# A change to a kernel

A Trainium2 kernel in Tile. Each change is traced through the code before it is run; then its result is given, and at the end why.

## The inputs

From the reference program:

~~~python
D_MODEL = 2048
BATCH = 1
SEQ = 256
DEPTH = 1
CHUNK = 64
MEM_LEN = 256
D_MIX = D_MODEL
D_POOL = D_MIX // 2
POOL_WINDOWS = (2, 4, 8, 16)
N_POOL_GROUPS = len(POOL_WINDOWS)
POOL_GROUP = D_POOL // N_POOL_GROUPS
D_GLA = D_MIX - D_POOL
GLA_HEADS = 4
GLA_DV = D_GLA // GLA_HEADS
GLA_DK = GLA_DV // 2
D_GLA_K = GLA_HEADS * GLA_DK
GLA_GATE_RANK = 16
GLA_GATE_TEMP = 16.0
XATTN_HEADS = 4
XATTN_HEAD_DIM = D_MODEL // XATTN_HEADS
D_FF = ((8 * D_MODEL // 3 + 255) // 256) * 256
RMS_EPS = 1e-6
IN_SPLITS = (D_POOL,
             D_POOL + D_GLA_K,
             D_POOL + 2 * D_GLA_K,
             D_POOL + 2 * D_GLA_K + D_GLA,
             D_POOL + 2 * D_GLA_K + 2 * D_GLA)
IN_COLS = D_POOL + 2 * D_GLA_K + 2 * D_GLA + GLA_GATE_RANK
kernel_name = "hymba_pool_gla_macaron_memxattn"
_drawn_inputs = setup_inputs
def setup_inputs(seed: int = 0) -> dict:
    key = jax.random.key(seed)
    ks = jax.random.split(key, 32)
    def dense(k, shape, fan_in):
        return jax.random.normal(k, shape, jnp.float32) * (fan_in ** -0.5)
    def gain(k, shape):
        return 1.0 + 0.02 * jax.random.normal(k, shape, jnp.float32)
    L = DEPTH
    return {
        "x": jax.random.normal(ks[0], (BATCH, SEQ, D_MODEL), jnp.float32),
        "mem": jax.random.normal(ks[1], (BATCH, MEM_LEN, D_MODEL), jnp.float32),
        "ffn1_norm": gain(ks[2], (L, D_MODEL)),
        "ffn1_w_gate": dense(ks[3], (L, D_MODEL, D_FF), D_MODEL),
        "ffn1_w_up": dense(ks[4], (L, D_MODEL, D_FF), D_MODEL),
        "ffn1_w_down": dense(ks[5], (L, D_FF, D_MODEL), D_FF),
        "mix_norm": gain(ks[6], (L, D_MODEL)),
        "w_in": dense(ks[7], (L, D_MODEL, IN_COLS), D_MODEL),
        "pool_w": dense(ks[8], (L, N_POOL_GROUPS, POOL_GROUP, POOL_GROUP), POOL_GROUP),
        "pool_scale": 1.0 + 0.1 * jax.random.normal(ks[9], (L, D_POOL), jnp.float32),
        "gla_w_a2": dense(ks[10], (L, GLA_GATE_RANK, D_GLA_K), GLA_GATE_RANK),
        "gla_b_a": 0.1 * jax.random.normal(ks[11], (L, D_GLA_K), jnp.float32),
        "gla_head_norm": gain(ks[12], (L, D_GLA)),
        "w_out": dense(ks[13], (L, D_MIX, D_MODEL), D_MIX),
        "xattn_norm": gain(ks[14], (L, D_MODEL)),
        "mem_norm": gain(ks[15], (L, D_MODEL)),
        "xattn_w_q": dense(ks[16], (L, D_MODEL, D_MODEL), D_MODEL),
        "xattn_w_kv": dense(ks[17], (L, D_MODEL, 2 * D_MODEL), D_MODEL),
        "xattn_w_o": dense(ks[18], (L, D_MODEL, D_MODEL), D_MODEL),
        "ffn2_norm": gain(ks[19], (L, D_MODEL)),
        "ffn2_w_gate": dense(ks[20], (L, D_MODEL, D_FF), D_MODEL),
        "ffn2_w_up": dense(ks[21], (L, D_MODEL, D_FF), D_MODEL),
        "ffn2_w_down": dense(ks[22], (L, D_FF, D_MODEL), D_FF),
        "final_norm": gain(ks[23], (D_MODEL,)),
    }
def setup_inputs(seed=0):
    import zlib
    import numpy as np
    out = dict(_drawn_inputs(seed))
    spreads = {}
    factors = {'ffn1_norm': 5.649,
     'mix_norm': 3.272,
     'gla_b_a': 3.692,
     'gla_head_norm': 8.0,
     'xattn_norm': 8.0,
     'mem_norm': 8.0,
     'ffn2_norm': 21.445,
     'final_norm': 8.263}
    for name, (base, spread) in spreads.items():
        noise = np.random.default_rng([zlib.crc32(name.encode()), seed]).standard_normal(out[name].shape)
        drawn = base * np.exp(spread * noise) if base else spread * noise
        out[name] = __import__('jax').numpy.asarray(drawn.astype(out[name].dtype))
    for name, factor in factors.items():
        out[name] = (out[name] * factor).astype(out[name].dtype)
    return out
~~~

## The kernel

This version passes the check below. Parts that the changes do not touch are left out, as marked.

~~~python
from contextlib import ExitStack
import concourse.bass as bass
import concourse.tile as tile
from concourse import mybir
from concourse.masks import make_identity
F32 = mybir.dt.float32
F32R = mybir.dt.float32r
AF = mybir.ActivationFunctionType
ALU = mybir.AluOpType
AX = mybir.AxisListType
PSUM = bass.MemoryType.PSUM
P = 128
D = 2048
S = 256
M = 256
FF = 5632
KT = D // P
NB = 512
# ... lines 19 to 21 left out
DV = 256
# ... lines 23 to 27 left out
class Stream:
    AHEAD = 2
    RAW = 3
    FIRST = 4
    def __init__(self):
        self.items = []
        self.units = []
        self.pending = []
        self.behind = set()
# ... lines 37 to 40 left out
    def op(self, f, after=0):
        self.pending.append((after, f))
        self._flush()
    def unit(self, load, f, split=None):
        self.items.append((len(self.units), f))
        self.units.append((load, split))
# ... lines 47 to 50 left out
    def emit(self, load, split):
        done, w, late = -1, {}, []
        for at, (u, f) in enumerate(self.items):
# ... lines 54 to 56 left out
            ahead = min(u, 1) if u < self.FIRST else self.AHEAD
            if u in self.behind:
                ahead = 1
            until = min(u + ahead, len(self.units) - 1)
            while done < until:
                done += 1
                shared = done == until and self.clump_behind(at)
                while late:
                    late.pop(0)()
                w[done], rest = split(done, self.units[done][1], shared)
                def finish(done=done, rest=rest):
                    if rest:
                        rest()
                    if done + self.RAW < len(self.units):
# ... lines 71 to 75 left out
            f(*w.pop(u))
def build(ctx, tc, I, out):
    nc = tc.nc
    st = Stream()
    head = ctx.enter_context(tc.tile_pool(name="head", bufs=1))
    main = ctx.enter_context(tc.tile_pool(name="main", bufs=1))
    wpool = ctx.enter_context(tc.tile_pool(name="wpool", bufs=1))
    const = ctx.enter_context(tc.tile_pool(name="const", bufs=1))
    tmp = ctx.enter_context(tc.tile_pool(name="tmp", bufs=1))
    psum = ctx.enter_context(tc.tile_pool(name="psum", bufs=4, space=PSUM))
    scope = {"stack": None}
    def open_scope(name, shared=None):
        def f():
            scope["shared"] = shared or {}
            scope["stack"] = ExitStack()
            scope["pool"] = scope["stack"].enter_context(
                tc.tile_pool(name=name, bufs=1, reuse_waits="tile")
            )
        return f
    def shared_tile(tag, n, dt, name, bufs):
# ... lines 96 to 101 stand in the diff
        return scope["pool"].tile([P, size], dt, tag=tag, name=name, bufs=bufs)[:, :n]
    def close_scope():
        scope["stack"].close()
        scope["stack"] = None
    def ptile(name):
        return psum.tile([P, 2, NB], F32, tag="ps", name=name)
    def four(ps):
        return ps.rearrange("p a (b c) -> p (a b) c", c=S)
    cnt = [0]
    def uid(s):
        cnt[0] += 1
        return f"{s}{cnt[0]}"
    def ctile():
        return scope["pool"].tile([P, 2, S], F32, tag="c", name=uid("c"), bufs=2)
    def ttile():
        return shared_tile("t", 2 * S, F32, uid("t"), 3).rearrange("p (a b) -> p a b", a=2)
    LINE = 32
    def whole_lines(pool, shape, dt, tag, name, bufs=1):
# ... lines 120 to 122 left out
        t = pool.tile([shape[0], -(-n // LINE) * LINE], dt, tag=tag, name=name, bufs=bufs)[:, :n]
# ... lines 124 to 141 left out
    sums = ctl("sums", [P, 2])
    chain = ctl("chain", [P, 2, 8])
    dram = ctx.enter_context(tc.tile_pool(name="dram", bufs=1, space=bass.MemoryType.DRAM))
    X = [dram.tile([S, 2 * NB], F32, tag=f"X{b}", name=f"X{b}") for b in range(2)]
    xs = main.tile([P, KT, 2, S], F32R, tag="xs", name="xs")
    ys = main.tile([P, KT, 2, S], F32R, tag="ys", name="ys")
# ... lines 148 to 157 left out
    def rsqrt(dst, sums, n, w):
        v, r = chain[:, 0, :w], chain[:, 1, :w]
        nc.vector.tensor_scalar(
            out=v, in0=sums, scalar1=0.25 / n, scalar2=0.25 * EPS, op0=ALU.mult, op1=ALU.add
# ... lines 162 to 172 left out
    def diagonal(col):
        d = scope["pool"].tile([P, P], F32, tag="diag", name=uid("diag"), bufs=2)
# ... lines 175 to 189 left out
                dst[:, kt + j, 0, :], v[:, j, :], AF.Copy, scale=gcol(gain + kt + j)
            )
        for j in range(4):
            lo = low_scaled(dst, kt + j, v[:, j, :], gcol(gain + kt + j))
        return hi, lo
    latest = {}
    def in_turn(engine, f):
        if engine in latest:
            with tc.issue_after(latest[engine].ins):
                latest[engine] = f()
        else:
            latest[engine] = f()
    def behind_weights(f):
        with tc.issue_after(latest["vector"].ins), tc.issue_after(latest["scalar"].ins):
            return f()
    def among_weights(f):
        scalar, vector = behind_weights(f)
# ... lines 207 to 212 stand in the diff
            out=lo, in0=src, in1=f32(hi), op=ALU.subtract
        ))
    def split(hi, lo, src):
        high = nc.scalar.copy(hi, src)
        return high, nc.vector.tensor_tensor(out=lo, in0=src, in1=f32(hi), op=ALU.subtract)
    def split_pair(dst, kt, src):
        split(dst[:, kt : kt + 2, 0, :], dst[:, kt : kt + 2, 1, :], src)
    def row_squares(src, c):
        for h in range(2):
            j = tmp.tile([P, S], mybir.dt.bfloat16, tag="q", name=uid("q"))
            nc.scalar.activation(j, src[h], AF.Square, accum_out=ss[:, h, c : c + 1])
    diag, rows = {}, {}
    def finish_norm(n, spread_too=True):
        nc.vector.tensor_reduce(out=sums, in_=ss[:, :, :n], axis=AX.X, op=ALU.add)
        done = rsqrt(Rcol, sums, D, 2)
        if spread_too:
            diag["R"] = [diagonal(Rcol[:, t : t + 1]) for t in range(2)]
        return done
    def spread_norm():
# ... lines 232 to 234 left out
        R = rows["R"] = scope["pool"].tile([P, S], F32, tag="R", name=uid("R"))
        nc.vector.tensor_copy(R, ps[:, 0, :S])
    def joined(ps, dst, scale=None, first=False):
        c = ctile()
        nc.scalar.copy(c, ps[:, :, S:])
        add = nc.vector.tensor_tensor(out=dst, in0=ps[:, :, :S], in1=c, op=ALU.add)
        if first:
            latest["vector"] = add
        if scale is not None:
            nc.vector.tensor_tensor(out=dst, in0=dst, in1=bc(scale), op=ALU.mult)
    def block_a(srcs, act, evict, delays=(0, 1)):
        n_k = 4 * len(srcs)
        held = {}
        def unit(gi):
            def fn(wh, wl):
                if gi == 0:
                    held["ps"] = [ptile(uid("pa")) for _ in range(2)]
                wh, wl = (w.rearrange("p (k n) -> p k n", n=NB) for w in (wh, wl))
                for kk in range(4):
                    k = 4 * gi + kk
                    last = k == n_k - 1
                    a = act[:, k]
                    for n in range(4):
                        ps = held["ps"][n // 2][:, n % 2, :]
                        cols = slice(n * P, (n + 1) * P)
                        parts = [(ps, wh[:, kk, cols], a.rearrange("p a b -> p (a b)")),
                                 (ps[:, S:], wl[:, kk, cols], a[:, 0, :])]
                        if last:
                            parts.reverse()
                        for i, (o, w, x) in enumerate(parts):
                            nc.tensor.matmul(
                                o, w, x, start=k == 0 and i == 0, stop=last and i == 1
# ... lines 267 to 272 left out
    def products(ps, act, k, h, wh, wl, first, last):
        tok = slice(h * P, (h + 1) * P)
        parts = [(act[:, k, 0, tok], wh), (act[:, k, 0, tok], wl), (act[:, k, 1, tok], wh)]
        for i, (a, w) in enumerate(parts):
            latest["product"] = nc.tensor.matmul(
                ps, a, w, start=first and i == 0, stop=last and i == 2
            )
    def block_t(srcs, act, evict, delays=(0, 0), amid=None):
        n_k = 2 * len(srcs)
        held = {}
        def unit(gi):
            def fn(wh, wl):
                if gi == 0:
                    held["ps"] = [ptile(uid("pt")) for _ in range(2)]
                wh, wl = (w.rearrange("p (k j n) -> p k j n", j=2, n=NB) for w in (wh, wl))
                quarters = [(j, kk) for j in range(2) for kk in range(2)]
                if amid is not None and gi == 0:
                    quarters.sort(key=lambda q: q[1])
                for n, (j, kk) in enumerate(quarters):
                    if amid is not None and n == (1 if gi else 3):
                        amid(gi)
                    k = 2 * gi + kk
                    for h in range(2):
                        products(held["ps"][j][:, h, :], act, k, h, wh[:, kk, j], wl[:, kk, j],
                                 k == 0, k == n_k - 1)
            return fn
        for gi, src in enumerate(srcs):
# ... lines 300 to 305 stand in the diff
        def __init__(self, name, act, pairs, over, room, where=None):
            self.name, self.act, self.pairs, self.over = name, act, pairs, over
            self.room, self.where, self.own = room, where or {}, where is None
        def make(self, g):
            act, i = self.act, self.pairs.index(g)
            n = 3 if self.over else 4
            if self.own and (i == 0 or i >= self.room):
                room, tag = (self.room, self.name) if i == 0 else (1, f"{self.name}{i}")
                t = scope["pool"].tile([P, room * 6 * P], F32R, tag=tag, name=uid(tag))
                held = min(len(self.pairs), self.room) if i == 0 else 1
                t = t[:, : held * 2 * n * P].rearrange("p (g a n s) -> p g a n s", a=2, n=n, s=P)
                self.where.update({i + k: t[:, k] for k in range(held)})
            own = self.where[i]
            a, k = jtile(), slice(2 * g, 2 * g + 2)
            nc.vector.tensor_tensor(
                out=a.rearrange("p (k s) -> p k s", k=2), in0=f32(act[:, k, 0, :]),
                in1=f32(act[:, k, 1, :]), op=ALU.add,
            )
            a = a.rearrange("p (n s) -> p n s", n=4)
            p11, p21, p12, p22 = (a[:, m] for m in range(4))
            nc.vector.tensor_tensor(out=p11, in0=p11, in1=p21, op=ALU.subtract)
            nc.vector.tensor_tensor(out=p21, in0=p22, in1=p21, op=ALU.subtract)
            nc.vector.scalar_tensor_tensor(
                out=p22, in0=p11, scalar=-1.0, in1=p22, op0=ALU.mult, op1=ALU.subtract
            )
            added = nc.vector.tensor_tensor(out=p12, in0=p12, in1=p22, op=ALU.add)
            split(own[:, 0], own[:, 1], a[:, 4 - n :])
            if self.over:
                split(act[:, 2 * g, 0, P:], act[:, 2 * g, 1, P:], p11)
            return None, added
        def parts(self, g):
            i, n = self.pairs.index(g), 3 if self.over else 4
            t = [[self.where[i][:, p, m] for p in range(2)] for m in range(n)]
            return [[self.act[:, 2 * g, p, P:] for p in range(2)]] + t if self.over else t
    SHARE = 768
    def low_parts(lo, src, hi, shared):
        n = lo.shape[1] - (SHARE if shared else 0)
        in_turn("vector", lambda: nc.vector.tensor_tensor(
            out=lo[:, :n], in0=src[:, :n], in1=f32(hi[:, :n]), op=ALU.subtract
        ))
        if shared:
            rest = nc.gpsimd.tensor_tensor(
                out=lo[:, n:], in0=src[:, n:], in1=f32(hi[:, n:]), op=ALU.subtract
            )
            tc.add_manual_dep(
                rest.ins, latest["vector"].ins.name,
                mybir.DependencyInfo(mybir.DependencyClass.Sync, mybir.DependencyReason.DATA),
                reason="between VectorE's sums",
            )
# ... lines 355 to 375 stand in the diff
        low_parts(tl, t, th, shared)
        return [[x.rearrange("p (b n) -> p b n", n=NB) for x in (th, tl, rh, rl)]], None
    def seven(banks, act, sums, g, fresh, ends, weights, order):
        th, tl, rh, rl = weights
        k0, k1, lo, hi = 2 * g, 2 * g + 1, slice(0, P), slice(P, S)
        a11, a12, a22 = ([act[:, k, p, t] for p in range(2)] for k, t in ((k0, lo), (k1, lo), (k1, hi)))
        s3, n1, n4, s2 = sums.parts(g)
        table = {
            "P1": (a11, rh[:, 0], rl[:, 0]), "P3": (n4, rh[:, 1], rl[:, 1]),
            "P2": (a12, rh[:, 2], rl[:, 2]), "P5": (n1, th[:, 0], tl[:, 0]),
            "P7": (s3, th[:, 1], tl[:, 1]), "P6": (s2, th[:, 2], tl[:, 2]),
            "P4": (a22, th[:, 3], tl[:, 3]),
        }
        for n in order:
            (a, b), wh, wl = table[n]
            for j, (x, w) in enumerate(((a, wh), (a, wl), (b, wh))):
                nc.tensor.matmul(
                    banks[n], x, w, start=n in fresh and j == 0, stop=n in ends and j == 2
                )
    def parts_tile():
        return scope["pool"].tile([P, 4, NB], F32, tag="sg", name=uid("sg"), bufs=2)
    def block_s(srcs, act, sums, order, evict, merge=None, sevens=None, late=0, home=parts_tile,
                more=False, amid=None, behind=None):
        sevens = [g for g in order if g in (sevens or sums.pairs)]
        held, seen = {"banks": {}}, set()
# ... lines 401 to 412 left out
        def unit_s(g):
            def fn(weights):
                if g == sevens[0]:
# ... lines 416 to 418 left out
                seen.update(fresh)
                ends = ("P1", "P5", "P6", "P7") if g == sevens[-1] else ()
# ... lines 421 to 426 left out
                seven(held["banks"], act, sums, g, fresh, ends, weights, order)
            return fn
        def unit_p(g):
            def fn(wh, wl):
                open_whole()
                wh, wl = (w.rearrange("p (k j n) -> p k j n", j=2, n=NB) for w in (wh, wl))
                def half(j):
                    for h in range(2):
                        n = names[j, h]
                        for kk in range(2):
                            products(held["banks"][n], act, 2 * g + kk, h, wh[:, kk, j],
                                     wl[:, kk, j], n not in seen and kk == 0,
                                     g == order[-1] and kk == 1 and (not more or j == h == 1))
                        seen.add(n)
                before = behind and behind.get(order.index(g))
                with ExitStack() as stack:
                    for j in (1, 0):
                        if before and j == before[0]:
                            stack.enter_context(tc.issue_after(before[1]().ins))
                        half(j)
            return fn
        def combine():
            e = held["e"] = home()
# ... lines 450 to 455 left out
            last = nc.vector.tensor_tensor(out=e[:, 3], in0=b[:, 1], in1=e[:, 1], op=ALU.add)
            if merge is not None:
                merge(e[:, 2:4], e[:, 0:2])
            return None, last
        def join(j):
# ... lines 461 to 464 left out
            among_weights(lambda: (None, nc.vector.tensor_tensor(
# ... lines 466 to 468 left out
        for at, g in enumerate(order):
            if g in sevens:
                st.unit(srcs[g], unit_s(g), split_seven)
                if g == sevens[-1]:
                    st.op(combine if merge else clump(lambda: among_weights(combine)), late)
            else:
                st.unit(srcs[g], unit_p(g))
            if at in (amid or {}):
                amid[at]()
# ... lines 478 to 480 left out
    def block_b(srcs, act, evict, delay=0):
        n_k = 4 * len(srcs)
        held = {}
        def unit(gi):
            def fn(wh, wl):
                if gi == 0:
                    held["ps"] = ptile(uid("pb"))
                wh, wl = (w.rearrange("p (k n) -> p k n", n=NB) for w in (wh, wl))
                for kk in range(4):
                    k = 4 * gi + kk
                    for h in range(2):
                        products(held["ps"][:, h, :], act, k, h, wh[:, kk], wl[:, kk],
# ... lines 493 to 501 left out
    def wblock(w, n0, k0=0, nk=KT):
        def src(k):
            return lambda raw: wload(raw.rearrange("p (k n) -> p k n", n=NB), w, k, 4, n0)
        return [src(k0 + k) for k in range(0, nk, 4)]
    loaded = []
    def wwide(w, n0, k0=0, nk=KT):
        def src(k):
            def load(raw):
                raw = raw.rearrange("p (k n) -> p k n", n=2 * NB)
                if len(loaded) < 3:
                    for kk in range(2):
                        parts = (0, NB) if not loaded else (0,)
                        for c in parts:
                            n = 2 * NB // len(parts)
                            wload(raw[:, kk : kk + 1, c : c + n], w, k + kk, 1, n0 + c, n)
                else:
                    wload(raw, w, k, 2, n0, 2 * NB)
                next(first_loads, None)
                loaded.append(1)
            return load
        return [src(k0 + k) for k in range(0, nk, 2)]
    def wtwo(wa, wb, n0, k0=0, nk=KT):
        def src(k):
            def load(raw):
                raw = raw.rearrange("p (k j n) -> p k j n", j=2, n=NB)
                for j, w in enumerate((wa, wb)):
                    wload(raw[:, :, j, :], w, k, 2, n0)
            return load
        return [src(k0 + k) for k in range(0, nk, 2)]
    def gain_columns(names, queue):
        t = rows["gain"] = scope["pool"].tile([P, P], F32, tag="gain", name=uid("gain"), bufs=2)
        if len(names) > 1:
            nc.gpsimd.memset(t, 0.0)
        for name, at, n in names:
            queue.dma_start(t[at : at + n, :], I[name].rearrange("o (k p) -> (o k) p", p=P))
    def turn_gains(lo, hi):
# ... lines 538 to 541 left out
        if lo == 0:
            latest["vector"] = copied
    xrows = {}
    def x_tile(b):
        xrows[b] = scope["pool"].tile([P, 2, 2 * NB], F32, tag="sg", name=uid("x"), bufs=2)
# ... lines 547 to 551 left out
        at = (c % 4) * S
# ... lines 553 to 564 left out
    def x_chunk(c):
# ... lines 566 to 572 left out
        for j in range(2):
            rows["parts", c, j] = split_scaled(xs, k + j, v[:, j, :], gcol(G_FFN1 + k + j))
        if c:
            latest["scalar"], latest["vector"] = rows["parts", c, 1]
# ... lines 577 to 580 left out
    def x_squares(c):
        with tc.issue_after(rows["parts", c, 1][0].ins):
# ... lines 583 to 599 left out
    def residual(scale, b, last=1):
        def evict(j, ps):
# ... lines 602 to 605 left out
            if j == last:
# ... lines 607 to 624 left out
    def fold(c, gain):
# ... lines 626 to 632 left out
        def parts():
            return split_four(xs, 4 * c, v, gain)
        among_weights(parts) if c >= 2 else parts()
        for h in range(2):
            q = tmp.tile([P, NB], F32, tag="j", name=uid("j"))
            nc.scalar.activation(q, x[:, h], AF.Square, accum_out=ss[:, h, c : c + 1])
    class IntoX:
        def __init__(self, pairs, after, orders, sevens, over=True, room=2, folds=(1, 1, 1, 1)):
            self.sums, self.folds = Sums("ye", ys, pairs, over, room), folds
            self.after, self.orders, self.sevens = after, orders, sevens
        def make_sums(self, after=None):
            for g, n in zip(self.sums.pairs, after or self.after):
                st.op(lambda g=g: among_weights(lambda: self.sums.make(g)), n)
    WHOLE = IntoX((0, 4), (2, 5), ((1, 2, 3, 5, 0, 6, 4, 7), (1, 2, 0, 3, 4, 5, 6, 7)),
                  ((0, 4), (0, 4)))
    MIXED = IntoX((0, 4), (1, 4), ((1, 2, 3, 6, 0, 5, 4, 7), (1, 2, 3, 0, 4, 5, 6, 7)),
                  ((0, 4), (0, 4)), room=2, folds=(1, 1, 2, 2))
    OUTPUT = IntoX((0, 4, 6), (0, 4, 9), ((1, 2, 3, 5, 0, 6, 4, 7), (1, 2, 0, 3, 4, 5, 6, 7)),
                   ((0, 4), (0, 4, 6)), room=3, folds=(1, 1, 2, 2))
# ... lines 652 to 658 stand in the diff
            if way.sevens[b]:
                block_s(cols, act, way.sums, way.orders[b], residual(scale, b, 0),
# ... lines 661 to 671 stand in the diff
    PAIRS, ORDER = (0, 2, 4, 6), (0, 1, 2, 3, 4, 6, 5, 7)
    CLEAR = 7
    def ffn(wg, wu, wd, down, amid=None, end=None):
        gate = {}
        x_sums = Sums("xe", xs, PAIRS, True, 4)
        def hidden():
            e = scope["pool"].tile([P, 4, NB], F32, tag="sg", name=uid("sg"), bufs=2)
            return {0: e[:, 2:4], 1: e[:, 0:2]}
        def ev_gate(j, c, fresh):
            if fresh and fresh == 1 + j:
                gate["new"] = hidden()
            g = gate["new"][j] if fresh else c
            gate[j] = g
            for h in range(2):
                nc.scalar.activation(g[:, h, :], c[:, h, :], AF.Silu, scale=Rcol[:, h : h + 1])
        def late_up(held, j, c):
            behind_weights(lambda: ev_up(j, c, held))
        def ev_up(j, c, held=gate):
# ... lines 690 to 695 left out
        def turn(g, k, queued=False):
            v = rows_turned(g)
            parts = lambda: split(ys[:, k : k + 4, 0, :], ys[:, k : k + 4, 1, :], v)
            among_weights(parts) if queued else parts()
        for i, g in enumerate(PAIRS):
            st.op(lambda g=g: among_weights(lambda: x_sums.make(g)), (2, 4, 6, 8)[i])
        for lo, n in FF_PARTS:
            whole = n == KT // 4
            for b in range(0, n - 1, 2):
                n0 = (lo + b) * NB
                if lo == b == 0:
                    block_t(wwide(wg, n0), xs, lambda j, ps: ev_gate(j, ps, 1), amid=amid)
                else:
                    block_s(wwide(wg, n0), xs, x_sums, ORDER, lambda j, c: ev_gate(j, c, 0))
                held, up = {}, {}
                into_down = whole and b
                if into_down:
                    st.behind.add(len(st.units) - 1)
                block_s(wwide(wu, n0), xs, x_sums, ORDER, up.__setitem__, late=1)
                st.op(lambda held=held: held.update(gate))
# ... lines 716 to 724 left out
            if n % 2:
# ... lines 726 to 731 left out
                block_s(wtwo(wu, wg, (lo + n - 1) * NB), xs, x_sums, ORDER, both)
# ... lines 733 to 737 left out
    st.op(lambda: spare_transposes(4))
    for c in range(8):
        st.op(lambda c=c: x_squares(c), min(c + 1, 6))
    def first_factor():
        nc.scalar.activation(chain[:, 1, 0:2], invc[:, 0:2], AF.Sqrt)
        done = finish_norm(8, False)
        return nc.scalar.activation(sums, Rcol, AF.Silu), done
    st.op(lambda: among_weights(first_factor), 6)
    st.op(more_gains, 14)
    st.op(lambda: turn_gains(G_MIX, G_END), 35)
    def in_ys(i):
        t = ys[:, 2 * i : 2 * i + 2].rearrange("p k a s -> p (k a s)")
        return t.rearrange("p (a n s) -> p a n s", a=2, n=4)
    qk_sums = Sums("qe", xs, (1, 3, 5), False, 3, {0: in_ys(6), 1: in_ys(7), 2: in_ys(5)})
    def down_first(wd, k0, nk, last, way):
        way.make_sums()
        if last:
# ... lines 755 to 766 stand in the diff
        t = whole_lines(scope["pool"], shape, F32, tag or name, uid(name), bufs)
        mix[name] = t
        return t
    def mixer_constants():
        keep = mt("keep", [P, S])
        nc.gpsimd.memset(keep, 1.0)
        for c in range(S // CH):
            nc.gpsimd.memset(keep[:, c * CH : c * CH + 1], 0.0)
        wa2 = mt("wa2", [32, H * DK])
        for i in range(2):
            nc.sync.dma_start(wa2[16 * i : 16 * i + 16, :], I["gla_w_a2"][0])
    st.op(mixer_constants, 2)
    def pair_of_m4():
        mt("m4", [P, 8 * S])
    def m4(i):
        return mix["m4"][:, 4 * S * i : 4 * S * (i + 1)]
    def as_four(t):
# ... lines 784 to 798 left out
    def means(g):
# ... lines 800 to 816 left out
        split_pair(ys, POOLED[g], src[:, :, PAD:])
    def load_pool(raw):
        nc.sync.dma_start(
            raw.rearrange("p (g t d) -> p g t d", g=4, t=2),
            I["pool_w"][0].rearrange("g (t p) d -> p g t d", p=P),
        )
    def pool_unit(wh, wl):
        wh, wl = (w.rearrange("p (g t d) -> p g t d", g=4, t=2) for w in (wh, wl))
        for at, g in enumerate((1, 2, 3, 0)):
# ... lines 826 to 828 left out
            for dt in range(2):
                parts = [(w, ct, a) for ct in range(2) for w, a in ((wh, 0), (wl, 0), (wh, 1))]
                for n, (w, ct, a) in enumerate(parts):
                    nc.tensor.matmul(
                        ps[:, dt, :], w[:, g, ct, dt * P : (dt + 1) * P],
                        ys[:, POOLED[g] + ct, a, :], start=n == 0, stop=n == 5,
                    )
            mix["pp", g] = ps
    def pool_out(g):
        for dt in range(2):
            last = split_scaled(ys, 2 * g + dt, mix["pp", g][:, dt, :], gcol(G_PS + 2 * g + dt))
        return last
    def load_a(raw):
        nc.sync.dma_start(
            raw[:, : KT * 16].rearrange("p (k c) -> p k c", c=16),
            w_in[:, 8 * NB :].rearrange("(k p) c -> p k c", p=P),
        )
    def split_a(w, raw):
        src = raw[:, : KT * 16].rearrange("p (k c) -> p k c", c=16)
# ... lines 848 to 850 left out
    def a_unit(w):
        ps = mix["pa"] = ptile(uid("pa"))
        w = w.rearrange("p (k c) -> p k c", c=P)
        for k in range(KT):
            nc.tensor.matmul(
                ps[:, 0, :], w[:, k, :], xs[:, k].rearrange("p a b -> p (a b)"),
# ... lines 857 to 865 left out
    def decay_logits():
        v = four(ptile(uid("pz")))
        for h in range(H):
            last = nc.tensor.matmul(
# ... lines 870 to 872 left out
        z, e = (as_four(m4(i)) for i in range(2))
# ... lines 874 to 878 left out
        return last
    def decay():
# ... lines 881 to 894 left out
        latest["vector"] = nc.vector.tensor_tensor(
# ... lines 896 to 909 left out
    def ev_qk(j, c):
# ... lines 911 to 922 left out
    def wide_home(tag="v"):
        t = mt("rows", [P, 4 * LINES if tag == "kq" else 4 * NB], tag)
        return t[:, : 4 * NB].rearrange("p (a n) -> p a n", a=4)
    def v_home():
        mix["v"] = wide_home()
        return mix["v"]
    def kq_home():
        return wide_home("kq")
# ... lines 931 to 934 left out
        j, at = divmod(col, NB)
# ... lines 936 to 943 left out
    def queries(h):
# ... lines 945 to 947 left out
        QD = mix["QD", h] = m4(h % 2)
        at = QD_AT
# ... lines 950 to 958 left out
        q, kd, QD, at = mix["q"][:, h, :], mix["k"][:, h, :], mix["QD", h], QD_AT
# ... lines 960 to 970 left out
    def attend(h):
# ... lines 972 to 981 left out
        if h % 2 == 0:
            if h == 0:
                pair_of_m4()
            mix["oz", h // 2] = as_four(m4(h // 2))
# ... lines 986 to 993 left out
    def head_norms():
# ... lines 995 to 1002 left out
        among_weights(lambda: (None, rsqrt(mix["r"], pn[:, 0, : 2 * H], DV, 2 * H)))
        nc.scalar.activation(mt("warm", [P, 2 * H]), mix["r"], AF.Silu)
    def ev_g(j, c):
        for t in range(2):
            nc.scalar.activation(c[:, t, :], c[:, t, :], AF.Silu, scale=Rcol[:, t : t + 1])
            for i in range(2):
                of = c[:, t, i * DV : (i + 1) * DV]
                at = 2 * (2 * j + i) + t
                nc.scalar.activation(of, of, AF.Copy, scale=mix["r"][:, at : at + 1])
        mix["gate", j] = c
    def gate(b):
        v = rows_turned(mix["gate", b])
        mix["turned", b] = rows["turned"]
        for p in range(2):
            h, t = 2 * b + p, ttile()
            for vt in range(2):
                nc.vector.scalar_tensor_tensor(
                    out=t[:, vt, :], in0=mix["oz", b][:, 2 * p + vt, :],
                    scalar=gcol(G_HN + 2 * h + vt), in1=v[:, 2 * p + vt, :],
                    op0=ALU.mult, op1=ALU.mult,
                )
            split_pair(ys, 8 + 2 * h, t)
    ORDER_IN = (0, 2, 4, 1, 5, 3, 6, 7)
    st.op(query_rows, 3)
# ... lines 1027 to 1037 stand in the diff
        head_squares(h)
    def scores_of(*hs):
        for h in hs:
            st.op(lambda h=h: scores(h))
# ... lines 1042 to 1047 stand in the diff
    for f, h, after in (
        (queries, 2, 1), (scores, 2, 1), (queries, 3, 1), (scores, 3, 1), (lambda _: turn_pool(), None, 2),
        (means, 1, 5), (means, 2, 6), (means, 3, 7), (means, 0, 8),
# ... lines 1051 to 1059 stand in the diff
    def pool_amid():
        st.unit(load_pool, pool_unit)
        for g in (1, 2, 3, 0):
            st.op(lambda g=g: among_weights(lambda: pool_out(g)))
    block_s(wwide(w_in, 6 * NB), xs, qk_sums, ORDER_IN, ev_g, home=kq_home, amid={6: pool_amid})
    st.behind.add(len(st.units) - 1)
    for b in (1, 0):
        st.op(lambda b=b: gate(b), 1)
    st.op(close_scope, 1)
    OUT_HOMES = {"T": [("kv", D, 2)], "xh": [("kv", D, 2), ("att", 3 * NB, 2)],
                 "xl": [("att", 3 * NB, 2), ("PT", D, 1)]}
    Q_HOMES = {"T": [("sg", D, 2)], "xh": [("att", 3 * NB, 2)],
               "xl": [("PT", D, 1), ("att", 3 * NB, 2)]}
    KV_TURNS = [("att", 3 * NB, 2)] * 2 + [("att", 3 * NB, 2), ("kv", D, 2), ("att", 3 * NB, 2)] * 3
    KV_HOMES = {"T": [("sg", D, 2)], "xh": KV_TURNS, "xl": KV_TURNS}
    def homes(of):
        return lambda: scope.update(shared={tag: list(of[tag]) for tag in of})
    st.op(open_scope("s_x"), 1)
    st.op(homes(OUT_HOMES), 1)
    xa = {}
    def xt(name, shape, dt=F32, tag=None, bufs=1):
        t = whole_lines(scope["pool"], shape, dt, tag or name, uid(name), bufs)
        xa[name] = t
        return t
    def mem_in():
        for h in range(2):
            t = xt(f"mem{h}", [P, D], tag="kv", bufs=2)
# ... lines 1087 to 1090 left out
    def mem_norm():
        nc.vector.tensor_reduce(out=sums, in_=ss, axis=AX.X, op=ALU.add)
        rsqrt(Rm, sums, D, 2)
        for h in range(2):
            nc.vector.tensor_scalar_mul(xa[f"mem{h}"], xa[f"mem{h}"], Rm[:, h : h + 1])
    def mem_fold(c):
# ... lines 1097 to 1103 left out
        split_four(xs, 4 * c, v, G_MEM)
    MIXED.make_sums()
    into_x(I["w_out"][0], ys, 1.0, G_X, spread_too=False, way=MIXED,
           behind={2: (1, lambda: mix["turned", 0])})
    st.op(homes(Q_HOMES))
    st.op(mem_in, 2)
    for c in range(4):
        st.op(lambda c=c: behind_weights(lambda: mem_squares(2 * c, 2 * c + 2)), c + 3)
    st.op(lambda: behind_weights(mem_norm), 7)
    w_q, w_kv, w_o = I["xattn_w_q"][0], I["xattn_w_kv"][0], I["xattn_w_o"][0]
    q_sums, Q_ORDER = Sums("ye", xs, (4, 5), True, 2), ((0, 1, 2, 3, 6, 4, 5, 7),
                                                        (0, 1, 4, 2, 5, 3, 6, 7))
    Q_SEVENS = ((4,), (4, 5))
    kv_sums = Sums("ye", xs, (0, 4, 2), True, 3)
    KEY_ORDER, KV_ORDER = (1, 5, 2, 0, 3, 6, 4, 7), (1, 5, 3, 0, 6, 4, 2, 7)
    held = {}
# ... lines 1120 to 1125 left out
    def turn_Q(b, j):
        k = 8 * b + 4 * j
        split(ys[:, k : k + 4, 0, :], ys[:, k : k + 4, 1, :], rows_turned(held["Q", b, j]))
    def turn_K(h):
        v = rows_turned(held["K", h])
        K = xa["K", h] = xt("K", [P, 4, 2, M], F32R, tag="kv", bufs=2)
        split(K[:, :, 0, :], K[:, :, 1, :], v)
    def ev_V(b):
        def evict(j, c):
            V = xa["V", 2 * b + j] = xt("V", [P, 2, 2, XHD], F32R, tag="kv", bufs=2)
            split(V[:, :, 0, :], V[:, :, 1, :], c)
        return evict
    def logits(h):
        ps = ptile(uid("pl"))
        for t in range(2):
            tok = slice(t * P, (t + 1) * P)
            parts = [(d, a, b) for d in range(4) for a, b in ((0, 0), (0, 1), (1, 0))]
            for i, (d, a, b) in enumerate(parts):
                nc.tensor.matmul(
                    ps[:, t, :M], ys[:, 4 * h + d, a, tok], xa["K", h][:, d, b, :],
                    start=i == 0, stop=i == 11,
                )
        nm, sm = xt("nm", [P, 2], bufs=2), xt("sm", [P, 2], bufs=2)
        nc.vector.tensor_reduce(out=nm, in_=ps[:, :, :M], axis=AX.X, op=ALU.max, negate=True)
        pr = xa["P", h] = xt("P", [P, 2, M], bufs=2)
# ... lines 1151 to 1163 left out
                    ps[:, mtile, t * P : (t + 1) * P], xa["P", h][:, t, mtile * P : (mtile + 1) * P], ident
# ... lines 1165 to 1171 left out
    def values(h):
        for p in range(2):
# ... lines 1174 to 1182 left out
            split_pair(ys, 4 * h + 2 * p, ps[:, :, :S])
# ... lines 1184 to 1187 left out
    for g, after in zip(q_sums.pairs, (3, 7)):
        st.op(lambda g=g: among_weights(lambda: q_sums.make(g)), after)
    for b in range(2):
        block_s(wwide(w_q, b * 2 * NB), xs, q_sums, Q_ORDER[b], ev_Q(b), sevens=Q_SEVENS[b])
# ... lines 1192 to 1196 left out
    st.op(homes(KV_HOMES))
    for g, after in zip(kv_sums.pairs, (0, 2, 5)):
        st.op(lambda g=g: among_weights(lambda: kv_sums.make(g)), after)
    for b in range(2):
        block_s(wwide(w_kv, b * 2 * NB), xs, kv_sums, KV_ORDER if b else KEY_ORDER,
                lambda j, c, b=b: held.__setitem__(("K", 2 * b + j), c),
                sevens=() if b else (0, 4))
# ... lines 1204 to 1209 left out
        block_s(wwide(w_kv, D + b * 2 * NB), xs, kv_sums, KV_ORDER, ev_V(b))
        for h in (2 * b, 2 * b + 1):
            st.op(lambda h=h: values(h), 1)
    st.op(homes(OUT_HOMES))
    OUTPUT.make_sums()
    into_x(w_o, ys, 1.0, G_FFN2, spread_too=False)
    st.op(close_scope, 1)
    st.op(open_scope("s_ffn2"), 1)
    fin = {}
    def last_gain():
        t = scope["pool"].tile([P, 4 * 6 * P], F32, tag="xe", name="gB")
        fin["gB"] = t[:, :D]
        nc.sync.dma_start(fin["gB"], I["final_norm"].partition_broadcast(P))
    def down_last(wd, k0, nk, last, way):
        if last:
            down_end(wd, k0, nk, way)
        else:
            way.make_sums()
            into_x(wd, ys, 0.5, None, k0, nk, way=way)
    def end_parts(b):
        def home():
            n = (4 * 6 * P, 4 * NB)[b]
            t = scope["pool"].tile([P, n], F32, tag=("xe", "T")[b], name=uid("eb"))
            return t[:, : 4 * NB].rearrange("p (a n) -> p a n", a=4)
        return home
    END_ORDER = ((1, 2, 3, 0, 4), (1, 2, 0, 3, 4))
    def down_end(wd, k0, nk, way):
        acc_ps, kept = {}, []
        def mm(b, k, h, wh, wl):
            wh, wl = (w.rearrange("p (k j n) -> p k j n", j=2, n=NB) for w in (wh, wl))
            for j in range(2):
# ... lines 1241 to 1243 left out
                if (nb, h) == (3, 1):
                    with tc.issue_after(latest["product"].ins):
                        for i in range(2):
                            for kk in range(2):
                                products(last_part(i), ys, k + kk, h, wh[:, kk, j, columns(i)],
                                         wl[:, kk, j, columns(i)], kk == 0, kk == 1)
                    continue
                for kk in range(2):
                    products(acc_ps[nb][:, h, :], ys, k + kk, h, wh[:, kk, j], wl[:, kk, j],
                             b == 0 and kk == 0, kk == 1)
                if h == 0:
                    update(nb, h)
# ... lines 1256 to 1261 left out
        def end_unit(b):
            def fn(wh, wl):
                kept.append((wh, wl))
                mm(b, nk - 2, 0, wh, wl)
            return fn
        def gained(nb, h):
            if (nb // 2, h) not in fin:
                t = scope["pool"].tile([P, 3 * NB], F32, tag=("xh", "xl")[nb // 2], name=uid("O"), bufs=2)
                fin[nb // 2, h] = t[:, : 2 * NB]
            return fin[nb // 2, h][:, nb % 2 * NB : (nb % 2 + 1) * NB]
        def update(nb, h):
            xn = x_cols(nb * NB, NB)[:, h]
            return nc.vector.scalar_tensor_tensor(
                out=xn, in0=acc_ps[nb][:, h, :], scalar=0.5, in1=xn, op0=ALU.mult, op1=ALU.add
            )
# ... lines 1277 to 1295 left out
        def in_order(ins):
            return tc.keep_in_program_order(ins)
        def row_factor(h, between=None):
            t, r = sums[:, h : h + 1], Rcol[:, h : h + 1]
# ... lines 1300 to 1317 left out
        def all_but_last(h):
            t = sums[:, h : h + 1]
# ... lines 1320 to 1323 left out
        def finish(engine, h, at, n, queue=nc.sync):
# ... lines 1325 to 1338 left out
        def second_half():
            act, dve, half = nc.scalar, nc.vector, NB // 2
            mm(0, nk - 2, 1, *kept[0])
            row_factor(0, lambda: in_order(update(0, 1)))
# ... lines 1343 to 1345 left out
            in_order(update(1, 1))
# ... lines 1347 to 1350 left out
            in_order(update(2, 1))
# ... lines 1352 to 1361 left out
            finish(act, 1, 0, NB)
            finish(act, 1, NB, NB, nc.scalar)
            finish(dve, 1, 3 * NB, NB)
        def ready_sqrt():
            tc.keep_in_program_order(nc.scalar.activation(sums, Rcol, AF.Sqrt))
        st.op(ready_sqrt, 8)
        st.op(last_gain, 7)
        for b in range(2):
            st.op(lambda b=b: fetch_x(b), 1 + 2 * b)
        for b in range(2):
            into = lambda j, ps: acc_ps.__setitem__(2 + j, ps)
            block_s(wwide(wd, b * 2 * NB, k0, nk - 2), ys, way.sums, END_ORDER[b],
                    into if b else residual(0.5, 0, None), early_parts(0.5, b), (0,),
                    home=end_parts(b), more=b == 1)
        for b in range(2):
            st.unit(wwide(wd, b * 2 * NB, k0 + nk - 2, 2)[0], end_unit(b))
            if b == 0:
                st.op(lambda: update(3, 1))
# ... lines 1380 to 1391 stand in the diff
            wpool.tile([P, 4 * NB], F32R, tag=t, name=f"{t}{u}", bufs=st.AHEAD + 1)
            for t in (("wh",) if own else ("wh", "wl"))
        ]
        if own:
            own(parts[0], raw)
            return parts, None
        hi, lo = parts
        step = {0: NB, 1: 2 * NB, 2: 2 * NB}.get(u, 4 * NB)
        for c in range(0, 4 * NB, step):
            part = slice(c, c + step)
            if u == 0 and c in (step, 2 * step):
                latest["scalar"] = rows["parts", 0, c // step - 1][0]
            if step < 4 * NB:
                split_weights(hi[:, part], lo[:, part], raw[:, part])
            else:
                in_turn("scalar", lambda: nc.scalar.copy(hi, raw))
                low_parts(lo, raw, hi, shared)
        return (hi, lo), None
    open_scope("s_ffn1")()
# ... lines 1411 to 1415 left out
_INS = ['x', 'mem', 'ffn1_norm', 'ffn1_w_gate', 'ffn1_w_up', 'ffn1_w_down', 'mix_norm', 'w_in',
# ... lines 1417 to 1438 left out
~~~

## The check

Each version is built for the chip and then run in the instruction-level simulator with its race detector on. The run must end, and the outputs must be finite and agree with the reference within bounds. A version can fail by a data race, a semaphore race, a deadlock, NaN or inf, wrong values, a read of memory that it has not written, or a refusal by the build. The simulator fills memory that was never written with NaN and refuses most reads of bytes that still belong to an earlier tile. Tile gives a tile its slot at its first write; tiles of one tag take their slots in the order in which the code first writes them, while other ready work may be reordered; a deadlock over slots is found when the kernel is built. The race detector takes semaphore waits and drains, with what follows from them, as order. Queue order serves between TensorE's matmuls and transposes, except in the row-tile case below; on another engine it does not order a compute instruction's write after an earlier compute instruction's read, whatever the distance. It also counts as data races, when nothing orders them, two engines on one PSUM bank and 32-partition quadrant, reads included; two matmuls from different row tiles of one tiling mode into one bank and quadrant; and two Pool instructions in which different Q7 cores both read or both write the same 16 partitions, the cores being counted from each operand's start partition. A wait on an engine's compute instruction covers its earlier compute instructions. Most reads of SBUF or PSUM bytes last written under another tensor's name are refused, padding included.

## Change 1, to the kernel above

~~~diff
--- before.py
+++ after.py
@@ -96,6 +96,8 @@
         homes = scope["shared"].get(tag)
         if homes:
             homes.append(homes.pop(0))
+            if callable(homes[-1]):
+                return homes[-1]()
             tag, size, bufs = homes[-1]
         else:
             size = n
@@ -207,6 +209,9 @@
         latest["vector"] = vector
         if scalar is not None:
             latest["scalar"] = scalar
+    def behind_sums(f):
+        with tc.issue_after(latest["sums"].ins):
+            f()
     def split_weights(hi, lo, src):
         in_turn("scalar", lambda: nc.scalar.copy(hi, src))
         in_turn("vector", lambda: nc.vector.tensor_tensor(
@@ -300,6 +305,7 @@
             st.unit(src, unit(gi))
         for j in range(2):
             st.op(lambda j=j: evict(j, held["ps"][j]), delays[j])
+    raws = {}
     def jtile():
         return tmp.tile([P, NB], F32, tag="j", name=uid("j"))
     class Sums:
@@ -355,21 +361,28 @@
     def clump(f):
         f.clump = True
         return f
-    def split_seven(u, raw, shared):
-        t = shared_tile("T", 4 * NB, F32, f"T{u}", 1)
+    block_sums = {}
+    def sum_blocks(u):
+        raw = raws[u]
+        t = block_sums[u] = shared_tile("T", 4 * NB, F32, f"T{u}", 1)
         w = raw.rearrange("p (b n) -> p b n", n=NB)
         v = t.rearrange("p (b n) -> p b n", n=NB)
-        th, tl = (
-            wpool.tile([P, 4 * NB], F32R, tag=n, name=f"{n}{u}", bufs=st.AHEAD + 1)
-            for n in ("wh", "wl")
-        )
-        rh, rl = (shared_tile(n, 3 * NB, F32R, f"{n}{u}", 2) for n in ("xh", "xl"))
         for o, a, b in (
             (v[:, 0:2], w[:, 1:3], w[:, 0:1].to_broadcast([P, 2, NB])),
             (v[:, 2], v[:, 0], w[:, 2]),
             (v[:, 3], v[:, 2], w[:, 3]),
         ):
             in_turn("vector", lambda: nc.vector.tensor_tensor(out=o, in0=a, in1=b, op=ALU.add))
+        latest["sums"] = latest["vector"]
+    def split_seven(u, raw, shared):
+        if u not in block_sums:
+            sum_blocks(u)
+        t = block_sums.pop(u)
+        th, tl = (
+            wpool.tile([P, 4 * NB], F32R, tag=n, name=f"{n}{u}", bufs=st.AHEAD + 1)
+            for n in ("wh", "wl")
+        )
+        rh, rl = (shared_tile(n, 3 * NB, F32R, f"{n}{u}", 2) for n in ("xh", "xl"))
         split_weights(rh, rl, raw[:, NB:])
         for c in (slice(0, 2 * NB), slice(2 * NB, 4 * NB)):
             in_turn("scalar", lambda: nc.scalar.copy(th[:, c], t[:, c]))
@@ -652,7 +665,7 @@
     REST = IntoX((0,), (2,), ((1, 2, 3, 4, 0, 5), None), ((0,), ()), False)
     END = IntoX((0,), None, None, None)
     def into_x(w, act, scale, gain=None, k0=0, nk=KT, spread_too=True, src=None, way=OUTPUT,
-               spread_at=3, behind=None):
+               spread_at=3, behind=None, sums_of=None):
         for b in range(2):
             st.op(lambda b=b: fetch_x(b, src), 2)
             cols = wwide(w, b * 2 * NB, k0, nk)
@@ -661,11 +674,14 @@
                         early_parts(scale, b), way.sevens[b], behind=None if b else behind)
             else:
                 block_t(cols, act, residual(scale, b))
+            if b and sums_of:
+                st.op(lambda u=len(st.units) + sums_of: sum_blocks(u), way.folds[2])
             if gain is not None:
                 for j in range(2):
                     st.op(lambda c=2 * b + j: fold(c, gain), way.folds[2 * b + j])
         if gain is not None:
-            st.op(lambda: finish_norm(4, spread_too), way.folds[3] + 1)
+            norm = lambda: finish_norm(4, spread_too)
+            st.op((lambda: behind_sums(norm)) if sums_of else norm, way.folds[3] + 1)
             if spread_too:
                 st.op(spread_norm, spread_at)
     FF_PARTS = ((0, 4), (4, 4), (8, 3))
@@ -755,12 +771,12 @@
             for g, after in zip(qk_sums.pairs[:2], (9, 11)):
                 st.op(lambda g=g: among_weights(lambda: qk_sums.make(g)), after)
         into_x(wd, ys, 0.5, G_MIX if last else None, k0, nk, src=None if k0 else I["x"][0],
-               way=way, spread_at=7)
+               way=way, spread_at=7, sums_of=3 if last else None)
     ffn(I["ffn1_w_gate"][0], I["ffn1_w_up"][0], I["ffn1_w_down"][0], down_first,
         amid_first)
-    st.op(close_scope, 1)
+    st.op(close_scope)
     MIX_HOMES = {"T": [("T", D, 1)], "xh": [("xh", 3 * NB, 1)], "xl": [("xl", 3 * NB, 1)]}
-    st.op(open_scope("s_mix", MIX_HOMES), 1)
+    st.op(open_scope("s_mix", MIX_HOMES))
     w_in = I["w_in"][0]
     mix = {}
     def mt(name, shape, tag=None, bufs=1):
@@ -1027,11 +1043,20 @@
     def low_rank():
         st.unit(load_a, a_unit, split_a)
         st.op(ev_a)
-    block_s(wwide(w_in, 2 * NB), xs, qk_sums, ORDER_IN, ev_qk, home=wide_home, amid={6: low_rank},
-            sevens=(1, 3))
+    def raw_parts_in(high, low):
+        of = {n: [(n, 3 * NB, 1), home, (n, 3 * NB, 1)] for n, home in (("xh", high), ("xl", low))}
+        return lambda: scope["shared"].update(of)
+    def raw_parts_in_ys():
+        return raw_parts_in(*(
+            lambda i=i: ys[:, 3 * i : 3 * i + 3].rearrange("p k a s -> p (k a s)") for i in range(2)
+        ))
+    def third_sums():
+        st.op(lambda: among_weights(lambda: qk_sums.make(5)))
+    st.op(raw_parts_in_ys())
+    block_s(wwide(w_in, 2 * NB), xs, qk_sums, (0, 2, 4, 1, 6, 3, 5, 7), ev_qk, home=wide_home,
+            amid={3: third_sums, 6: low_rank})
     st.op(lambda: turn_qk(1), 1)
     st.op(lambda: turn_qk(0), 2)
-    st.op(lambda: among_weights(lambda: qk_sums.make(5)), 2)
     st.op(decay, 2)
     def head(h):
         attend(h)
@@ -1042,6 +1067,7 @@
     def queries_of(*hs):
         for h in hs:
             st.op(lambda h=h: behind_weights(lambda: queries(h)))
+    st.op(lambda: scope["shared"].update({n: [(n, 3 * NB, 1)] for n in ("xh", "xl")}))
     block_s(wwide(w_in, 0), xs, qk_sums, ORDER_IN, ev_pool, home=wide_home,
             behind={0: (0, decay_logits)}, sevens=(1, 3),
             amid={4: lambda: queries_of(0, 1), 6: lambda: scores_of(0, 1)})
@@ -1051,9 +1077,6 @@
         (head, 0, 9), (head, 1, 9), (head, 2, 10), (head, 3, 10), (lambda _: head_norms(), None, 15),
     ):
         st.op(lambda f=f, h=h: f(h), after)
-    def raw_parts_in(high, low):
-        of = {n: [(n, 3 * NB, 1), home, (n, 3 * NB, 1)] for n, home in (("xh", high), ("xl", low))}
-        return lambda: scope["shared"].update(of)
     st.op(raw_parts_in(("v", 4 * NB, 1), ("m4", 8 * S, 1)))
     block_s(wwide(w_in, 4 * NB), xs, qk_sums, ORDER_IN, ev_v, home=v_home)
     st.op(raw_parts_in(("v", 4 * NB, 1), ("kq", 4 * LINES, 1)))
@@ -1380,12 +1403,11 @@
         st.op(second_half)
     ffn(I["ffn2_w_gate"][0], I["ffn2_w_up"][0], I["ffn2_w_down"][0], down_last, end=END)
     st.op(close_scope)
-    raws = {}
     def load(u):
         raws[u] = wpool.tile([P, 4 * NB], F32, tag="raw", name=f"raw{u}", bufs=st.RAW)
         st.units[u][0](raws[u])
     def split_unit(u, own, shared):
-        raw = raws.pop(u)
+        raw = raws[u]
         if own is split_seven:
             return split_seven(u, raw, shared)
         parts = [
~~~

### Trace

1. The diff hunk by hunk.
- `shared_tile`: a callable home returns its own view.
- `behind_sums`: issues a call behind `latest["sums"]`.
- `raws = {}` moves up in `build`, and `split_unit` reads `raws[u]` instead of popping it.
- `split_seven`: the three VectorE sums into tag "T" move to `sum_blocks(u)`, kept in `block_sums`.
- `into_x`: `sums_of` adds an early `sum_blocks` op and puts `finish_norm` behind it.
- ffn1's last down passes `sums_of=3`; `close_scope` and `open_scope("s_mix")` go from delay 1 to 0.
- The w_in 2*NB block: order (0,2,4,1,6,3,5,7), three sevens, `third_sums` after index 3, the second seven's xh/xl in ys 0 to 5.
- Before the next block the homes return to one each; `raw_parts_in` moves up.

2. Stream order. Call U0 the first unit of the qk block. The bodies of `_flush` and lines 54 to 56 are left out. The printed delays need `op(f, n)` to run after n more units, and a delay of 35 is overtaken by shorter ones. At unit u here (past the `FIRST` units and not in `behind`), splits reach u + `AHEAD` = u + 2 before `f(*w.pop(u))`. A load of done + `RAW` follows the split of done.

3. Does `sum_blocks` name the right unit? `u=len(st.units) + sums_of` is bound when the b = 1 block is already listed, so it gives U0 + 3. No printed `st.unit` is called between there and `block_s(wwide(w_in, 2 * NB)`. Index 3 of the new order is g = 1, a member of the pairs (1, 3, 5). It is therefore the first seven, with the matching weight layout.

4. Is raw U0+3 loaded at that time? The way for a 12-deep down appears to be REST (order 1,2,3,4,0,5), whose default `folds[2]` is 1; the choosing line is left out. The op runs after unit U0, with splits done to U0+2. The load of U0+3 belongs to the finish of split U0, and at most the latest finish is held in `late`. So `raws[U0+3]` exists, and its DMA is a tracked writer. Split U0+3 follows at unit U0+1 and takes the kept tile with `block_sums.pop(u)`. Later sevens find no entry and compute their own sums.

5. Does keeping `raws[u]` hold a slot? It is a Python reference only; a slot is released by its accessors, not by the dictionary. `raws` is now defined before any closure uses it. This closes.

6. Which pool does T come from? The close and open have delay 0, so they run before U0, and `sum_blocks` runs after U0 in s_mix with the T home of `MIX_HOMES`. The evictions of the last `block_t` also have delay 0 but are listed earlier. Units U0 to U0+2 are not sevens and take no shared tile, so nothing is split out of the wrong scope.

7. Folds 2 and 3 have delay 1 and now run after the close. Do they read a tile of a closed scope? The line that sets `x` is left out; `x_tile` takes "sg" from the scope's pool, so it may be so. The w_o call already has this shape: OUTPUT folds are (1,1,2,2) and `st.op(close_scope, 1)` follows, so folds 2 and 3 come after the close there. The form is therefore accepted by the builder; whether T makes a cycle of it is a separate question.

8. Suppose T lies on bytes of the last x tile. Then its first add waits for the readers of x. In `fold` those are presumably the PE transposes (lines left out) and the ACT `Square`. Neither stands under `issue_after`: only `parts` goes through `among_weights`, behind the sums on VectorE. The chain runs x readers, then T's adds, then the fold's low parts. For a ring, the transposes would have to need something behind the sums. PSUM has four "ps" slots: the new block takes what appears to be two, and folds 2 and 3 take one each, while the old `pt` tiles are evicted before. The transposes can run without waiting for `parts`. No ring is visible.

9. `behind_sums(norm)` runs after U0+1, when `latest["sums"]` is set. It adds edges on VectorE from an earlier instruction to later ones; the reduce of `ss` needs the squares, which do not need it. No ring here either.

10. Homes in the qk block. `raw_parts_in_ys()` runs after unit U0-1, with splits done to U0+1; the first seven splits at unit U0+1. The list [xh, view, xh] rotates: U0+3 gets tile xh, U0+5 gets the ys view, U0+6 tile xh. Split U0+5 is written at unit U0+3 ahead of that unit's products, and it needs no xh slot. Split U0+6 is written at unit U0+4, after the products of U0+3 that free xh. The single buffer therefore never waits on later code. T has one slot and is read only within its `sum_blocks` and its split.

11. Shapes and bytes: `ys[:, 3*i:3*i+3]` flattens to 3 × 2 × 256 = 1536 = `3 * NB`, in F32R like the requested tile. ScalarE copies all 1536 columns of hi, and VectorE subtracts all of lo, before the matmuls read them under the name ys. The views cover k 0 to 5; the sums sit in k 12 to 15 (`in_ys(6)`, `in_ys(7)`) and 10 to 11 (`in_ys(5)`). They are disjoint. The previous readers of k 0 to 11 are the last down's matmuls, ordered by Tile as write after read. The pool's writes of ys come in later blocks.

12. Third pair: `third_sums` is listed after index 3, so `make(5)` runs after U0+3, before unit U0+6 reads `parts(5)`. It reads xs 10 and 11, written by fold 2 after U0. `make(1)` and `make(3)` keep delays 9 and 11. All three are written before their sevens.

13. PSUM with the last seven at index 6: the combine now follows U0+6, not U0+5. `spread_norm`, delay 7, also falls after U0+6 and may be listed ahead of the combine while the block holds the slots. Is that a deadlock? Its product waits for a slot; the combine reads the P banks and stands behind `latest["vector"]`/`latest["scalar"]`. `spread_norm`'s printed copy into R does not set `latest`, and its hidden lines are not guessed at. The seven's matmuls precede it too. The combine can run and free slots, then `spread_norm`, then `a_unit`, which `low_rank` lists after the combine. The order of first writes holds.

14. Leaving the block: with the low-rank unit the next block starts at U0+9. The reset runs with splits done to U0+10, and the next seven is U0+12. No ys view is handed out later, and the following `raw_parts_in` calls use tuples as before.

15. Weighing. The third seven has its sums, and each new write has a tracked order. The riskiest access is T's early write in s_mix while folds still read the old scope; it is closed by `among_weights(parts)` covering only the split and not x's readers. The late `spread_norm` slot comes next. What remains is in hidden lines of `fold` and `open_whole`. The forecast is a pass.

Verdict before the run: it passes the check (chance of passing: 74 in 100).

### Result

The version passed the check. It also gave the right result on a Trainium2 chip.

## Why change 1 passed

A near version deadlocked:

~~~text
DeadlockException: Deadlock detected!
Tile u195_5965 (needed by I-5966, InstMemset from kernel.py::807) is waiting for a slot of tag 'kq' of pool 's_mix' (bufs=1); all of that tag's slots are held by kq177_5537.
Tile raw149_5655 (needed by I-5656, InstDMACopy from kernel.py::510) is waiting for a slot of tag 'raw' of pool 'wpool' (bufs=3); all of that tag's slots are held by raw146_5497, raw147_5561, raw148_5616.
Tile xl146_5649 (needed by I-5651, InstTensorTensor from kernel.py::215) is waiting for a slot of tag 'm4' of pool 's_mix' (bufs=1); all of that tag's slots are held by m4176_5518.
[cut]
~~~

From that version to this one:

~~~diff
--- before.py
+++ after.py
@@ -97,4 +97,6 @@
         if homes:
             homes.append(homes.pop(0))
+            if callable(homes[-1]):
+                return homes[-1]()
             tag, size, bufs = homes[-1]
         else:
@@ -1045,7 +1047,11 @@
         of = {n: [(n, 3 * NB, 1), home, (n, 3 * NB, 1)] for n, home in (("xh", high), ("xl", low))}
         return lambda: scope["shared"].update(of)
+    def raw_parts_in_ys():
+        return raw_parts_in(*(
+            lambda i=i: ys[:, 3 * i : 3 * i + 3].rearrange("p k a s -> p (k a s)") for i in range(2)
+        ))
     def third_sums():
         st.op(lambda: among_weights(lambda: qk_sums.make(5)))
-    st.op(raw_parts_in(("v", 4 * NB, 1), ("m4", 8 * S, 1)))
+    st.op(raw_parts_in_ys())
     block_s(wwide(w_in, 2 * NB), xs, qk_sums, (0, 2, 4, 1, 6, 3, 5, 7), ev_qk, home=wide_home,
             amid={3: third_sums, 6: low_rank})
@@ -1062,4 +1068,5 @@
         for h in hs:
             st.op(lambda h=h: behind_weights(lambda: queries(h)))
+    st.op(lambda: scope["shared"].update({n: [(n, 3 * NB, 1)] for n in ("xh", "xl")}))
     block_s(wwide(w_in, 0), xs, qk_sums, ORDER_IN, ev_pool, home=wide_home,
             behind={0: (0, decay_logits)}, sevens=(1, 3),
~~~

The home lists now rotate through three sevens in the qk block, and a list stays in force after that block until another replaces it. The easiest break was in the sevens after it. ffn1 has 132 units, so qk takes 132 to 140, `a_unit` included, and the `w_in, 0` block starts at 141; its sevens are 144 and 146.

In the near version the list was [own tag, second home, own tag] and nothing reset it before unit 146 was split; the next `raw_parts_in` call is listed after that block. Units 135, 137, 138 and 144 take own, second, own, own; 146 takes the second home, tag `m4`. That is the message's `xl146_5649`, waiting on `m4176_5518`. That tile is likely the pair that `decay_logits` uses and that `QD = mix["QD", h] = m4(h % 2)` still serves. The queries and scores of heads 2 and 3 are listed after this block, so the split waits for a slot that later work frees; `raw149_5655` then waits for raws 146 to 148. The `kq` wait is likely downstream; the message is cut.

Two lines prevent it. `raw_parts_in_ys()` gives a view of a standing tile, which needs no slot. `st.op(lambda: scope["shared"].update(...))` resets both lists before 144 is split, so 146 uses its own tag. The rule, that tiles take slots at first write in code order, comes from the check; the message shows only which tiles hold the slots. Either line alone was not run.

The trace in hindsight. Steps 10 and 14 decided it: the rotation gives U0+3 the tile, U0+5 the view and U0+6 the tile, and the reset runs after U0+8, with splits done to U0+10, before the seven at U0+12. Recounted with U0 = 132, these hold. Step 14 stopped at U0+12; the seven that would have taken the second home again is U0+14, unit 146, so the reset's purpose was not shown. The final step ranked T's early write riskiest instead.

The result settles the doubts of steps 7, 8 and 13: no slot cycle from the early scope change, T or the late `spread_norm`. Steps 4, 7, 8 and 13 leaned on left-out lines or on "appears".

To carry over. When a rotating list of borrowed slots gains a use, count the rotation into the following block and check that no entry there hands out a tag whose slots are all held by tiles freed only by work that in turn waits behind that split.
